# A change to a kernel

A Trainium2 kernel in raw Bass. Each change is traced through the code before it is run; then its result is given, and at the end why.

## The inputs

From the reference program:

~~~python
D_MODEL = 1024
BATCH = 1
SEQ = 512
DEPTH = 1
DEC_BATCH = 8
DEC_SEQ = 8
PAST_LEN = 256
PAGE_SIZE = 128
D_A = 512
CONV_W = 31
N_HEADS = 8
N_KV = 2
GROUP = N_HEADS // N_KV
HEAD_DIM = 64
D_ATT = N_HEADS * HEAD_DIM
N_IDX_HEADS = 4
D_IDX = 64
TOPK_MAX = 256
N_BUCKETS = 32
MAX_DIST = 128
Q_BLOCK = 128
D_C = 512
N_CGROUPS = 8
CHUNK = 128
N_EXPERTS = 16
N_GROUPS = 4
EXPERTS_PER_GROUP = N_EXPERTS // N_GROUPS
TOP_K_EXPERTS = 2
D_EXPERT = 512
ALPHA = (2 * DEPTH) ** 0.25
BETA = (8 * DEPTH) ** -0.25
LN_EPS = 1e-5
SPLIT_SIZES = [2 * D_A, D_ATT, N_KV * HEAD_DIM, N_KV * HEAD_DIM, N_IDX_HEADS * D_IDX, D_IDX, N_IDX_HEADS, 2 * D_C, 3 * D_MODEL]
SPLIT_OFFSETS = [int(o) for o in np.cumsum(SPLIT_SIZES)[:-1]]
D_IN = int(sum(SPLIT_SIZES))
kernel_name = "hybrid_conv_dsa_gmlp_moe_step"
~~~

The reference program's inputs, by name, type and shape:

~~~text
x_prompt: float32 [1, 512, 1024]
x_sample: float32 [8, 8, 1024]
cache_k: float32 [1, 20, 128, 2, 64]
cache_v: float32 [1, 20, 128, 2, 64]
cache_kidx: float32 [1, 20, 128, 64]
state_conv: float32 [1, 8, 30, 512]
page_table: int32 [8, 2]
c_prompt: float32 [1, 1024]
c_sample: float32 [8, 1024]
w_ada: float32 [1, 1024, 6144]
b_ada: float32 [1, 6144]
w_in: float32 [1, 1024, 6212]
b_in: float32 [1, 6212]
conv_k: float32 [1, 31, 512]
conv_b: float32 [1, 512]
lnA_g: float32 [1, 512]
lnA_b: float32 [1, 512]
lnC_g: float32 [1, 512]
lnC_b: float32 [1, 512]
w_s: float32 [1, 8, 128, 128]
b_s: float32 [1, 8, 128]
w_pa: float32 [1, 512, 1024]
w_pb: float32 [1, 512, 1024]
w_pc: float32 [1, 512, 1024]
w_o: float32 [1, 1024, 1024]
ln1_g: float32 [1, 1024]
ln1_b: float32 [1, 1024]
ln2_g: float32 [1, 1024]
ln2_b: float32 [1, 1024]
rel_table: float32 [32, 8]
w_router: float32 [1024, 16]
router_bias: float32 [16]
w_e_gate: float32 [1, 16, 1024, 512]
w_e_up: float32 [1, 16, 1024, 512]
w_e_down: float32 [1, 16, 512, 1024]
~~~

## The kernel

This version passes the check below. Parts that the changes do not touch are left out, as marked.

~~~python
import math
from contextlib import ExitStack
import numpy as np
import concourse.bass as bass
from concourse import mybir
F32 = mybir.dt.float32
I32 = mybir.dt.int32
ALU = mybir.AluOpType
ACT = mybir.ActivationFunctionType
AX = mybir.AxisListType
P = 128
D = 1024
KT = D // P
SEQ, NB, ST = 512, 8, 8
NS = NB * ST
NTOK = SEQ + NS
NT = 5
# ... lines 18 to 20 left out
DA, CW = 512, 31
# ... lines 22 to 25 left out
NE, NG, DE = 16, 4, 512
TOPK_P, TOPK_S = 128, 66
ALPHA = 2.0 ** 0.25
EPS = 1e-5
SLEN = 640
TABLE_END = 511
NEG, REPL, SELD = -1e30, -3e38, -2e38
# ... lines 33 to 38 stand in the diff
FIRST = [sum(NB_AT[:i]) for i in range(NE + 1)]
NBLK = FIRST[NE]
MIN_CAP = BLK * min(BLOCKS_OF)
MORE = -(-(NTOK - MIN_CAP) // TS)
TILES = -(-NBLK * BLK // TS)
NOV = 10
NHI = TILES + NOV
FAR_ROWS = TILES * TS
SLOTS = NHI * TS
FAR = 65536.0
C_A, C_AG, C_Q, C_K, C_V, C_QI, C_KI, C_WI, C_U, C_VV, C_G = 0, 512, 1024, 1536, 1664, 1792, 2048, 2112, 2116, 2628, 3140
# ... lines 50 to 56 stand in the diff
SLOT = 4096
GATED_AT = SLOT + SLOT // 2
A_CON = 0
A_RING = K_N
A_MG = A_RING + 3 * SLOT
A_HT = A_MG + 8 * NTOK
# ... lines 63 to 84 left out
A_SM = A_GT + 4 * HALF + 70
# ... lines 86 to 103 left out
A_QM = A_KTS + NB * PAST
A_VP = A_QM + 2 * (NB * P + P)
# ... lines 106 to 112 stand in the diff
A_H2 = A_R + 2 * D
A_H2T = A_H2 + 2 * D
A_RO = A_H2T + D
assert A_VP + 16 * P <= A_QK and A_HOT + 4 * P + 60 <= A_AE and A_RO + 1119 + R_ALL <= A_SM and SLEN <= NT * 512
A_G = A_BC
A_HG = A_G + 2 * D
A_DOWN3 = A_XR
A_HE = A_XR
A_HET = A_HE + 2 * DE
# ... lines 122 to 134 stand in the diff
        plan += [("acc", 2 * g, 0, 6), ("adp", g + 1), ("acc", 2 * g + 1, 0, 3), ("mT", g + 1), ("mod", g + 1), ("acc", 2 * g + 1, 3, 6)]
    plan += [("acc", 6, 0, 6)]
# ... lines 137 to 243 left out
class Steps:
    def __init__(self, eng, sem):
        self.eng, self.sem, self.n = eng, sem, 0
    def done(self, ins):
        ins.then_inc(self.sem, 1)
        self.n += 1
        return self.n
    def need(self, n=None):
        self.eng.wait_ge(self.sem, self.n if n is None else n)
    def link(self, ins):
        self.done(ins)
        self.need()
def build(nc, I, O, con_d, oh_d):
    tab_d = nc.dram_tensor("tables", [8, P, SLEN], F32).ap()
# ... lines 258 to 269 stand in the diff
        v = arena[:, at:at + n]
        if len(dims) == 2:
            v = v.rearrange("p (a b) -> p a b", b=dims[1])
        elif len(dims) == 3:
            v = v.rearrange("p (a b c) -> p a b c", b=dims[1], c=dims[2])
        elif len(dims) == 4:
            v = v.rearrange("p (a b c d) -> p a b c d", b=dims[1], c=dims[2], d=dims[3])
        return v
    con = V(A_CON, K_N)
    ident = con[:, K_ID:K_ID + P]
# ... lines 280 to 290 left out
    UN, VN = V(A_UN, NT, 512), V(A_VN, NT, 512)
    QT, KTT, QIT, KIT = V(A_QK, NC, NTOK), V(A_QK + 4 * NTOK, NTOK), V(A_QK + 5 * NTOK, 2, NTOK), V(A_QK + 7 * NTOK, NTOK)
    WS, BD, VA = V(A_WS, NCG, P), V(A_BD, NCG, NB, ST), V(A_VA, NT, P)
    PAR, PARH = V(A_PAR, NR), V(A_PAR + NR, NR)
# ... lines 295 to 297 left out
    BM, LP, PTT = V(A_BM, 2, 512), V(A_LP, 2, 512), V(A_PT, 2, 512)
    GT, PJ = V(A_GT, 2, HALF), V(A_GT + 2 * HALF, 2, HALF)
    sm = lambda o, n: arena[:, A_SM + o:A_SM + o + n]
    WI, MX8, STAT, MV, RSTD, NEGM, RSUM, RINV = sm(0, 20), sm(20, 8), sm(28, 12), sm(40, 2), sm(42, 1), sm(43, 2), sm(45, 2), sm(47, 2)
    VEPS, HALFN, BS2 = sm(49, 1), sm(50, 1), sm(51, 8)
# ... lines 303 to 318 left out
    X1, XR, R, H2, H2T = V(A_X1, NT, D), V(A_XR, 2, D), V(A_R, 2, D), V(A_H2, 2, D), V(A_H2T, KT, P)
# ... lines 320 to 322 left out
    SBUF_, SRES = V(r0 + 570, NT, 22), V(r0 + 680, NT, 22)
    RB, SUM5, SA, SB_, WGA, WGB = V(r0 + 790, 16), V(r0 + 806, 5), V(r0 + 811, 5), V(r0 + 816, 5), V(r0 + 821, 5), V(r0 + 826, 5)
# ... lines 325 to 349 stand in the diff
             "par": "T", "ck": "T", "ws": "T", "st": "T", "cT": "T", "mT": "T", "xT": "T", "xTs": "T", "kv": "T", "cvp": "T",
             "cvs": "T", "lnA1": "T", "lnA2": "T", "yc": "T", "pt": "T", "kit": "T", "kts": "T", "h2T": "T",
             "bd": "A", "oh": "A", "mix": "A", "dots": "A", "lg": "A", "pv": "A", "rt": "A", "cum": "A", "near": "A", "cnt": "A", "tk": None}
    ring_name = lambda key: "A" if key in EARLY[3:] else kinds[key[0]]
# ... lines 354 to 361 left out
    mm = Banks(banks[0:3], keys_of("M"), sem("mm_full"), [sem(f"mm_free{b}") for b in range(3)])
    tt = Banks(banks[3:5], keys_of("T"), sem("t_full"), [sem(f"t_free{b}") for b in range(2)])
    at = Banks(banks[5:8], keys_of("A"), sem("at_full"), [sem(f"at_free{b}") for b in range(3)])
# ... lines 365 to 375 left out
    whole_ring = arena[:, A_RING:A_RING + 3 * SLOT]
    wslot = lambda k: whole_ring[:, ring_at[k][0]:ring_at[k][0] + SLOT]
    def quarter_tiles(bank):
        return bank.rearrange("p (k n) -> p k n", n=P)
# ... lines 380 to 386 stand in the diff
    def each_further(eng, nov, one):
        with eng.If(nov > 0):
            with eng.Fori(0, NOV // 2) as i:
                for p in range(2):
                    with eng.If(nov > 2 * i + p):
                        one(2 * i + p, i, p)
    named = {}
    def ev(name):
        if name not in named:
            named[name] = sem(name)
        return named[name]
# ... lines 398 to 403 left out
    rows_of = lambda t: P if t < 4 else NS
# ... lines 405 to 505 left out
    def _(sp):
# ... lines 507 to 514 left out
        sp.dma_start(ints[0:1, I_PG:I_PG + 16], I["page_table"].rearrange("b g -> (b g)").unsqueeze(0)).then_inc(ev("page_ids"), 16)
# ... lines 516 to 522 left out
        def load_rows():
# ... lines 524 to 535 left out
            sp.dma_start(BC["lg"], I["ln1_g"].partition_broadcast(P)).then_inc(ev("rows_in"), 16)
            sp.dma_start(BC["lb"], I["ln1_b"].partition_broadcast(P)).then_inc(ev("rows_in"), 16)
        for _, what, n in sp_order:
            if what == "ring":
                if n < 2:
# ... lines 541 to 546 stand in the diff
                    sp.dma_start(W1[:, :, 128:132], w_in_cols(C_WI, C_WI + 4)).then_inc(ev("w132_in"), 16)
                load_weights(sp, n)
            elif what == "pages":
# ... lines 550 to 553 left out
                with sp.Fori(4 * n, 4 * n + 4) as g:
                    page = sp.value_load(ints[0:1, bass.ds(g, 1)], min_val=0, max_val=NPOOL - 1)
                    sp.dma_start(arena[:, bass.ds(g * P + A_KP, P)].rearrange("p (z d) -> p z d", z=2),
                                 I["cache_kidx"][0, bass.ds(page, 1)].rearrange("a s d -> (a s) d").unsqueeze(1).broadcast_to([P, 2, HD])).then_inc(ev("pages_in"), 16)
                    sp.dma_start(arena[:, bass.ds(g * P + A_VP, P)],
                                 I["cache_v"][0, bass.ds(page, 1)].rearrange("a s n d -> (a s) (n d)")).then_inc(ev("pages_in"), 16)
            elif what == "rows":
                load_rows()
            else:
                if n == 0:
                    sp.wait_ge(*tt.full(("kit", 3)))
                with sp.Fori(4 * n, 4 * n + 4) as g:
                    page = sp.value_load(ints[0:1, bass.ds(g, 1)], min_val=0, max_val=NPOOL - 1)
                    sp.dma_start(arena[:, bass.ds(g * P + A_KP, P)],
                                 I["cache_k"][0, bass.ds(page, 1)].rearrange("a s n d -> (a s) (n d)")).then_inc(ev("kpages_in"), 16)
        sp.wait_ge(ev("merged"), 48)
        sp.dma_start(WRT, I["w_router"].rearrange("(k p) e -> p k e", p=P)).then_inc(ev("router_in"), 16)
        sp.dma_start(RCON, con_d[:, K_N:K_ALL]).then_inc(ev("router_in"), 16)
        sp.dma_start(RB, I["router_bias"][0:1, :].partition_broadcast(P)).then_inc(ev("router_in"), 16)
# ... lines 573 to 584 left out
        sp.wait_ge(slot_out, rel[("wo", 1)])
        expert_weights(sp, 1, 3)
# ... lines 587 to 592 stand in the diff
            e = sp.value_load(ints[0:1, I_ORD + TURNS[i]:I_ORD + TURNS[i] + 1], min_val=0, max_val=NE - 1)
            z = 3 * (i % 2)
            sp.wait_ge(ev("hid_full"), FIRST[i - 1])
            if i == 9:
                sp.dma_start(BC2[:, 0, :], mod_d[0:1, 5 * D:6 * D].partition_broadcast(P)).then_inc(ev("rows2_in"), 16)
                sp.dma_start(BC2[0:NS, 1, :], bass.AP(mod_d.tensor, 6 * D + 5 * D, [[6 * D, NB], [0, ST], [1, D]])).then_inc(ev("rows2_in"), 16)
                sp.dma_start(BC2[:, 2, :], I["ln2_g"].partition_broadcast(P)).then_inc(ev("rows2_in"), 16)
                sp.dma_start(BC2[:, 3, :], I["ln2_b"].partition_broadcast(P)).then_inc(ev("rows2_in"), 16)
            expert_weights(sp, e, z)
            expert_weights(sp, e, z + 1)
            if i >= 3:
                sp.wait_ge(ev("dn_full"), FIRST[i - 2])
            else:
                sp.wait_ge(ev("weights_up"), 1)
            expert_down(sp, e, i % 3)
        sp.wait_ge(ev("further_known"), 1)
        nov = sp.value_load(ints[0:1, I_NOV:I_NOV + 1], min_val=0, max_val=NOV)
        def further_weights(s, i, p):
            e = sp.value_load(ints[0:1, bass.ds(s + I_E, 1)], min_val=0, max_val=NE - 1)
            sp.wait_ge(ev("hid_full"), s + (NBLK - 1))
            expert_weights(sp, e, 3 * p)
            expert_weights(sp, e, 3 * p + 1)
# ... lines 615 to 626 stand in the diff
        sp.wait_ge(ev("state_out"), 16)
        sp.wait_ge(ev("newv_out"), 16 * NT)
        sp.wait_ge(ev("vchunk_out"), 16)
    @block.gpsimd
    def _(pool):
        own = Steps(pool, ev("pool_own"))
        own.done(pool.memset(AE[:, :, 0:30], 0.0))
        own.done(pool.memset(HALFN, -0.5))
        def load_bada(n):
            if n >= 6:
                pool.wait_ge(ev("mod_row"), n - 5)
            pool.dma_start(bada_buf(n), I["b_ada"][:, 512 * n:512 * n + 512].partition_broadcast(9)).then_inc(ev(bada_in(n)[0]), 16)
# ... lines 639 to 641 left out
        def rstd(n, t=None):
            rstds[0] += 1
            pool.wait_ge(ev("var_ready"), rstds[0])
            pool.tensor_tensor(RSTD[0:n] if t is None else RSTDT[0:n, t:t + 1], VEPS[0:n], HALFN[0:n], ALU.pow).then_inc(ev("rstd_ready"), 1)
        for key in plan:
# ... lines 647 to 658 stand in the diff
                    for a, b, c in ((0, C_U, 1024), (1024, C_V, 128), (1152, C_WI, 4)):
                        pool.dma_start(BB[:, a:a + c], b_in[:, b:b + c].partition_broadcast(P)).then_inc(ev("biasb"), 16)
                    pool.dma_start(BB[:, 1156:1668], I["lnC_g"].partition_broadcast(P)).then_inc(ev("biasb"), 16)
                    pool.dma_start(BB[:, 1668:2180], I["lnC_b"].partition_broadcast(P)).then_inc(ev("biasb"), 16)
# ... lines 663 to 669 left out
            elif kind == "nat":
# ... lines 671 to 674 left out
                if what == "w":
# ... lines 676 to 678 left out
                    if t < 4:
                        dst = O["new_v_prompt"][0, 0, t * P:t * P + P].rearrange("s n d -> s (n d)")
                    else:
                        dst = O["new_v_sample"][0].rearrange("b s n d -> (b s) (n d)")
                    pool.dma_start(dst, VA[0:rows_of(t), t, :]).then_inc(ev("newv_out"), 16)
# ... lines 684 to 686 left out
                else:
# ... lines 688 to 691 left out
                    if t == 4:
                        pool.wait_ge(ev("v_full"), NT)
                        pool.dma_start(O["new_vchunk_sample"][0].rearrange("b t c -> (b t) c"), VN[0:NS, 4, :]).then_inc(ev("vchunk_out"), 16)
            elif kind == "lnA1":
                rstd(rows_of(key[1]))
            elif kind == "proj":
                _, x, f, h = key
                n = pair_no[(x, f, h)]
# ... lines 700 to 707 stand in the diff
                else:
                    own.link(pool.tensor_tensor(PJ[:, z, :], GT[:, z, :], PJ[:, z, :], ALU.mult))
# ... lines 710 to 726 left out
                    pool.wait_ge(ev("rows_in"), 16 * 9)
                rstd(n, t)
# ... lines 729 to 740 stand in the diff
            with pool.If(nov > s):
# ... lines 742 to 775 stand in the diff
        b_in = I["b_in"][0]
# ... lines 777 to 780 left out
        for n in range(NKV):
            act.dma_start(PRN[R_Q:R_Q + 4, n * HD:n * HD + HD],
                          b_in[C_Q + n * 256:C_Q + n * 256 + 256].rearrange("(c d) -> c d", d=HD)).then_inc(ev("small_in"), 16)
            act.dma_start(PRN[R_KI:R_KI + 1, n * HD:n * HD + HD], b_in[C_KI:C_KI + HD].unsqueeze(0)).then_inc(ev("small_in"), 16)
# ... lines 785 to 787 left out
        act.dma_start(PRN[NR:NR + 16, :], I["b_ada"][0, 0:2 * D].rearrange("(r n) -> r n", n=P)).then_inc(ev("small_in"), 16)
        act.dma_start(CKN[0:CW, :], I["conv_k"][0]).then_inc(ev("convk_in"), 16)
        def exps(u):
            i, c = units[u]
            if i != "s":
                k = P * (i + 1)
                for n in range(NKV):
                    act.wait_ge(ev("logits_up"), 2 * u + n + 1)
                    act.activation(LP[:, n, 0:k], LP[:, n, 0:k], ACT.Exp, bias=NEGM[:, n:n + 1], accum_out=RSUM[:, n:n + 1]).then_inc(ev("exp_done"), 1)
            else:
                act.wait_ge(ev("logits_up"), 32 + u - 15)
                act.activation(LP[:, 0, 0:320], LP[:, 0, 0:320], ACT.Exp, bias=NEGM[:, 0:1], accum_out=RSUM[:, 0:1]).then_inc(ev("exp_done"), 1)
        for key in plan:
# ... lines 801 to 845 left out
            elif kind == "fm" and key[1] != "a":
# ... lines 847 to 858 left out
                else:
                    dst, r = {"q": (QT[:, j], R_Q + j), "k": (KTT, R_K), "ki": (KIT, R_KI), "qi": (QIT[:, j % 2], R_QI + j)}[name]
# ... lines 861 to 878 left out
            elif kind in ("cvp", "cvs"):
                n, dst = (CW - 1, PTT[0:CW - 1, 0, :]) if kind == "cvp" else (NS, PTT[0:NS, 1, :])
# ... lines 881 to 890 left out
            elif kind == "nat":
# ... lines 892 to 898 left out
                else:
                    dst = UN if what == "u" else VN
# ... lines 901 to 906 left out
            elif kind == "lnA2":
# ... lines 908 to 910 left out
                for j in range(NJ):
                    if j == NJ - 1:
                        own.need()
                    last = act.activation(YT["A"][:, j, t * P:t * P + n], tt.tile(key)[:, j * P:j * P + n], ACT.Silu,
                                          bias=PAR[:, R_LB + j:R_LB + j + 1], scale=PAR[:, R_LG + j:R_LG + j + 1])
# ... lines 916 to 934 left out
            elif kind == "h2T":
# ... lines 936 to 941 left out
                act.activation(H2T[:, 4 * h:4 * h + 4, 0:n], src[:, :, 0:n], ACT.Copy).then_inc(tt.free(key), 1)
                if h == 1:
                    act.wait_ge(ev("r_known"), t + 1)
                    act.activation(X1[0:n, t, :], R[0:n, t % 2, :], ACT.Identity, bias=NMRT[0:n, t:t + 1], scale=RSTDT[0:n, t:t + 1]).then_inc(ev("x1_up"), 1)
            elif kind == "rt":
# ... lines 947 to 949 left out
                act.activation(TH[0:n, t, :], at.tile(key)[0:n, 0:NE], ACT.Tanh, scale=0.5).then_inc(at.free(key), 1)
        def rows_up(g, z):
            act.wait_ge(ev("gt_full"), g + 1)
            act.activation(HG[:, z, 0:4, :], quarter_tiles(banks[3]), ACT.Copy).then_inc(ev("gt_a"), 1)
        rows_up(0, 0)
        act.activation(HG[:, 0, 4:8, :], quarter_tiles(banks[4]), ACT.Copy).then_inc(ev("gt_b"), 1)
        for b in range(NBLK + 2):
            if b < NBLK:
                act.wait_ge(ev("hid_full"), b + 1)
                act.activation(HEB[:, b % 3, :], banks[b % 3][:, 0:P], ACT.Silu).then_inc(ev("he_silu"), 1)
            if b in tile_behind:
                g = tile_behind[b]
# ... lines 962 to 995 stand in the diff
        link, done, need = own.link, own.done, own.need
        ts, tt_, stt = dve.tensor_scalar, dve.tensor_tensor, dve.scalar_tensor_tensor
# ... lines 998 to 1001 left out
        def aggregate(n, width):
            stats_n[0] += 1
            link(dve.bn_aggr(MV[0:n], STAT[0:n, 0:width]))
            ts(VEPS[0:n], MV[0:n, 1:2], EPS, None, ALU.add).then_inc(ev("var_ready"), 1)
            dve.wait_ge(ev("var_ready"), stats_n[0])
            dve.wait_ge(ev("rstd_ready"), stats_n[0])
        def conv():
# ... lines 1009 to 1013 left out
            for j in range(NJ):
                ts(ACC[:, j, 0:SEQ], AES[:, j, 0:SEQ], CK[:, j, 0:1], PAR[:, R_CB + j:R_CB + j + 1], ALU.mult, ALU.add).then_inc(conv_n, 1)
            for j in range(NJ):
                ts(acc_s[j], old_s(j, 0), CK[:, j, 0:1], PAR[:, R_CB + j:R_CB + j + 1], ALU.mult, ALU.add).then_inc(conv_n, 1)
# ... lines 1018 to 1092 left out
        def place_tokens(ps):
# ... lines 1094 to 1105 left out
            dve.sem_inc(ev("order_known"), 1)
# ... lines 1107 to 1119 left out
            link(tt_(EQ, SLM, to_all(CAP), ALU.is_gt))
# ... lines 1121 to 1123 left out
            link(stt(EQ, SLM, -FAR, MSK, ALU.add, ALU.mult))
            link(dve.tensor_reduce(SA, EQ, AX.X, ALU.min))
# ... lines 1126 to 1141 stand in the diff
            link(dve.tensor_reduce(SUM5, GATE, AX.X, ALU.add))
            link(dve.reciprocal(SUM5, SUM5))
            link(tt_(GATE, GATE, SUM5.unsqueeze(2).broadcast_to([P, NT, NE]), ALU.mult))
            for s_, w_ in ((SA, WGA), (SB_, WGB)):
                link(tt_(EQ, SLM, s_.unsqueeze(2).broadcast_to([P, NT, NE]), ALU.is_equal))
# ... lines 1147 to 1149 left out
            tt_(OHW, OHW, WGAB.unsqueeze(2).broadcast_to([P, 2 * NT, NHI]), ALU.mult).then_inc(ev("rows_weighted"), 1)
        def further_tiles():
# ... lines 1152 to 1159 left out
            dve.sem_inc(ev("further_known"), 1)
        for key in plan:
# ... lines 1162 to 1218 left out
            elif kind == "fm" and key[1] == "a":
# ... lines 1220 to 1229 left out
                bias = PAR[:, R_A + j:R_A + j + 1]
# ... lines 1231 to 1377 left out
            elif kind == "wo":
# ... lines 1379 to 1405 left out
                if h == 1:
# ... lines 1407 to 1412 left out
                    for z in range(2):
                        c2 = slice(512 * z, 512 * z + 512)
                        stt(h2[:, c2], h2[:, c2], rs, BC["sh" + pick][0:n, c2], ALU.mult, ALU.add).then_inc(ev("h2_ready"), 1)
                    ts(NMRT[0:n, t:t + 1], mean, rs, -1.0, ALU.mult, ALU.mult).then_inc(ev("r_known"), 1)
# ... lines 1417 to 1419 left out
            elif kind == "near":
# ... lines 1421 to 1425 left out
                else:
                    link(tt_(NEAR, NEAR, ps[:, 0:1], ALU.add))
                    link(dve.tensor_copy(ints[:, I_L:I_L + 1], NEAR))
                    dve.sem_inc(ev("first_list"), 1)
                dve.sem_inc(at.free(key), 1)
            if kind == "rt":
                route(key[1])
# ... lines 1433 to 1447 stand in the diff
        def finish_x1(n):
            t = n // 2
            x1 = X1[0:rows_of(t), t, :]
            if n % 2 == 0:
                link(stt(x1, x1, ALPHA, BC["lg"][0:rows_of(t)], ALU.mult, ALU.mult))
            else:
                link(stt(x1, BC["lb"][0:rows_of(t)], ALPHA, x1, ALU.mult, ALU.add))
        for b in range(NBLK + 1):
# ... lines 1456 to 1460 left out
            if b < NBLK:
                dve.wait_ge(ev("he_silu"), b + 1)
                tt_(HEB[:, b % 3, :], HEB[:, b % 3, :], banks[b % 3][:, P:2 * P], ALU.mult).then_inc(ev("he_ready"), 1)
                if 6 <= b < 6 + 2 * NT:
                    if b == 6:
# ... lines 1466 to 1471 stand in the diff
            if b in tile_behind:
                g = tile_behind[b]
                rows_up(g, g % 2)
            if b >= 1:
                dve.wait_ge(ev("flip_full"), b)
                dve.tensor_copy(HETB[:, (b - 1) % 2], banks[5][:, 0:P].rearrange("p (c t) -> p c t", t=BLK)).then_inc(ev("het_up"), 1)
            if b == 2:
                spread_up()
        nov = dve.value_load(ints[0:1, I_NOV:I_NOV + 1], min_val=0, max_val=NOV)
        def further(s, i, p):
            rows_up(s + TILES, far_buf(p))
            dve.wait_ge(ev("he_silu"), s + (NBLK + 1))
            tt_(HE[:, p, :], HE[:, p, :], banks[1], ALU.mult).then_inc(ev("he_ready"), 1)
# ... lines 1485 to 1506 stand in the diff
            for k, (a, b) in enumerate(pairs_):
                last = pe.matmul(out, a, b, start=k == 0, stop=k == len(pairs_) - 1)
            return last
        def flip(out, src):
            return pe.transpose(out, src, ident[0:src.shape[0], 0:src.shape[0]])
# ... lines 1512 to 1541 left out
        for key in plan:
# ... lines 1543 to 1833 left out
            for lk in released:
                if last_use[lk] == pos[key]:
                    pe.wait_ge(ring_of.full_sem, ring_of.at[key] + 1)
                    pe.sem_inc(slot_out, 1)
        def row_list():
            pe.wait_ge(ev("slots_ready"), 1)
            pe.wait_ge(ev("gt_a"), 1)
            group(banks[3][:, 0:NHI], [(OHL[0:rows_of(t), NT * c + t, :], OHH[0:rows_of(t), NT * c + t, :]) for c in range(2) for t in range(NT)]).then_inc(ev("lst_full"), 1)
        def row_weights():
            pe.wait_ge(ev("rows_weighted"), 1)
            pe.wait_ge(ev("gt_b"), 1)
            group(banks[4][:, 0:NHI], [(OHL[0:rows_of(t), NT * c + t, :], OHW[0:rows_of(t), NT * c + t, :]) for c in range(2) for t in range(NT)]).then_inc(ev("wts_full"), 1)
# ... lines 1846 to 1855 stand in the diff
            if positive(g):
                pe.wait_ge(ev("gt_a"), g)
                pe.wait_ge(ev("gt_b"), g)
            for k in range(KT):
                last = pe.transpose(banks[3 + k // 4][:, (k % 4) * P:(k % 4) * P + P], G[:, z, k:D:KT], ident)
            last.then_inc(ev("gt_full"), 1)
        def hidden(b):
# ... lines 1863 to 1875 left out
            last.then_inc(ev("hid_full"), 1)
# ... lines 1877 to 1913 left out
        nov = pe.value_load(ints[0:1, I_NOV:I_NOV + 1], min_val=0, max_val=NOV)
        def further(s, i, p):
# ... lines 1916 to 1935 left out
            group(banks[7], [(HET[:, p, k, :], w[:, k, 512:D]) for k in range(NJ)]).then_inc(ev("dn_full"), 1)
# ... lines 1937 to 1944 left out
def constants():
# ... lines 1946 to 1953 left out
    c[0:ST, K_E8:K_E8 + P] = np.arange(ST)[:, None] == f % ST
    c[:, K_BLK:K_BLK + NB] = row // ST == np.arange(NB)[None, :]
    c[:, K_KEY:K_KEY + NE] = -np.arange(NE)[None, :] + 1e6 * np.maximum(2 - np.arange(NE), 0)
    c[:, K_NUM:K_NUM + NE] = np.arange(NE)
    c[:, K_BASE:K_BASE + NE] = [BLK * FIRST[TURNS.index(r)] - 1 for r in range(NE)]
# ... lines 1959 to 1964 stand in the diff
    c[:, K_N + R_LO:] = np.arange(TS) - TS
    return c
INPUTS = ["x_prompt", "x_sample", "cache_k", "cache_v", "cache_kidx", "state_conv", "page_table", "c_prompt", "c_sample",
          "w_ada", "b_ada", "w_in", "b_in", "conv_k", "conv_b", "lnA_g", "lnA_b", "lnC_g", "lnC_b", "w_s", "b_s",
          "w_pa", "w_pb", "w_pc", "w_o", "ln1_g", "ln1_b", "ln2_g", "ln2_b", "rel_table", "w_router", "router_bias",
# ... lines 1970 to 1975 left out
def kernel(**inputs):
# ... lines 1977 to 1979 left out
    arrays, I, O = {}, {}, {}
    for name in INPUTS:
# ... lines 1982 to 1985 left out
        I[name] = nc.dram_tensor("in_" + name, a.shape, mybir.dt.from_np(a.dtype), kind="ExternalInput").ap()
    for name, a in (("constants", constants()), ("buckets", buckets())):
        arrays[name] = a
        I[name] = nc.dram_tensor(name, a.shape, F32, kind="ExternalInput").ap()
    for name, shape in OUTPUTS:
        O[name] = nc.dram_tensor(name, shape, F32, kind="ExternalOutput").ap()
# ... lines 1992 to 1994 left out
~~~

## The check

Each version is built for the chip and then run in the instruction-level simulator with its race detector on. The run must end, and the outputs must be finite and agree with the reference within bounds. A version can fail by a data race, a semaphore race, a deadlock, NaN or inf, wrong values, a read of memory that it has not written, or a refusal by the build. The simulator fills memory that was never written with NaN and refuses most reads of bytes that still belong to an earlier tile. The race detector takes semaphore waits and drains, with what follows from them, as order. Queue order serves between TensorE's matmuls and transposes, except in the row-tile case below; on another engine it does not order a compute instruction's write after an earlier compute instruction's read, whatever the distance. It also counts as data races, when nothing orders them, two engines on one PSUM bank and 32-partition quadrant, reads included; two matmuls from different row tiles of one tiling mode into one bank and quadrant; and two Pool instructions in which different Q7 cores both read or both write the same 16 partitions, the cores being counted from each operand's start partition. A wait on an engine's compute instruction covers its earlier compute instructions. Most reads of SBUF or PSUM bytes last written under another tensor's name are refused, padding included.

## Change 1, to the kernel above

~~~diff
--- before.py
+++ after.py
@@ -33,6 +33,7 @@
 BIG = 1e30
 TS = 128
 BLK = 32
+YRS = 4
 TURNS = [0, 1, 2, 11, 3, 12, 4, 13, 5, 6, 7, 8, 14, 9, 10, 15]
 BLOCKS_OF = [3, 3, 5, 5, 4, 4, 3, 3, 3, 3, 3, 2, 2, 2, 2, 2]
 NB_AT = [BLOCKS_OF[r] for r in TURNS]
@@ -50,7 +51,7 @@
 D_IN = 6212
 NW = 132
 R_A, R_Q, R_K, R_QI, R_KI, R_G, R_CB, R_LG, R_LB, R_BS, NR = 0, 8, 12, 13, 15, 16, 40, 44, 48, 52, 60
-K_ID, K_PEN, K_TRI, K_ONE, K_PENS, K_E8, K_BLK, K_KEY, K_NUM, K_BASE, K_CAP, K_TOK, K_STEP, K_N = 0, 128, 256, 384, 512, 576, 704, 712, 728, 744, 760, 776, 784, 794
+K_ID, K_PEN, K_TRI, K_ONE, K_PENS, K_E8, K_BLK, K_KEY, K_NUM, K_BASE, K_CAP, K_TOK, K_STEP, K_DEST, K_LEFT, K_QTR, K_N = 0, 128, 256, 384, 512, 576, 704, 712, 728, 744, 760, 776, 784, 794, 804, 805, 806
 R_LT, R_THR, R_HI, R_LO = 0, NE * NE, NE * NE + MORE, NE * NE + MORE + NHI + 1
 R_ALL = R_LO + TS
 K_ALL = K_N + R_ALL
@@ -106,7 +107,7 @@
 A_RING2 = A_HT
 A_BC = A_AE
 A_X1 = A_BC + 8 * D
-assert 2 * NT * 23 + 732 <= D
+assert 2 * NT * 23 + 784 <= D
 A_HOT = A_RING2 + 3 * SLOT
 A_XR = A_X1 + NT * D
 A_R = A_XR + 2 * D
@@ -122,13 +123,14 @@
 A_Y = A_HET + 2 * DE
 assert A_Y + 2 * D <= A_DOWN3 + SLOT
 A_YR = A_MG
-A_HEB = A_YR + 2 * max(BLOCKS_OF) * 256
+A_HEB = A_YR + YRS * 256
 A_HETB = A_HEB + 3 * P
 assert A_HETB + 2 * P <= A_MG + 4 * D
 A_GA = A_RING2
 A_BC2 = A_HG + 2 * D
 assert A_BC2 + 4 * D <= A_X1
-A_O = A_H2
+A_O = A_RING
+assert NT * D <= 2 * SLOT
 def make_plan():
     plan = [("cT",), ("adp", 0), ("par",), ("mT", 0)] + [("xT", f) for f in range(KT)] + [("xTs",), ("mod", 0)]
     for g in range(3):
@@ -258,12 +260,12 @@
     row_d = nc.dram_tensor("table_rows", [8, SLEN], F32).ap()
     mod_d = nc.dram_tensor("mod", [9, 6 * D], F32).ap()
     h2_d = nc.dram_tensor("h2", [NTOK, D], F32).ap()
-    y_d = nc.dram_tensor("expert_rows", [SLOTS, D], F32).ap()
+    y_d = nc.dram_tensor("expert_rows", [2 * SLEN + P, D], F32).ap()
     with ExitStack() as ctx:
         build_in(nc, ctx, I, O, con_d, oh_d, row_d, tab_d, mod_d, h2_d, y_d)
 def build_in(nc, ctx, I, O, con_d, oh_d, row_d, tab_d, mod_d, h2_d, y_d):
     arena = ctx.enter_context(nc.sbuf_tensor("arena", [P, A_END], F32))
-    ints = ctx.enter_context(nc.sbuf_tensor("ints", [P, 96], I32))
+    ints = ctx.enter_context(nc.sbuf_tensor("ints", [P, 160], I32))
     sem = lambda name: ctx.enter_context(nc.semaphore(name))
     def V(at, *dims):
         n = int(np.prod(dims))
@@ -325,25 +327,25 @@
     SLM, EQ = V(r0 + 831, NT, NE), V(r0 + 911, NT, NE)
     WRT = V(r0 + 991, KT, NE)
     CNT, OVER, BEFORE, TEXP = sm(92, 16), sm(108, 16), sm(124, 16), sm(140, 16)
-    TOTAL, NMEAN, SQUARES, RSTD2 = sm(28, 5), sm(33, 5), sm(62, 5), sm(67, 5)
+    TOTAL, NMEAN, SQUARES, RSTD2, EPSN = sm(28, 5), sm(33, 5), sm(62, 5), sm(67, 5), sm(38, 1)
     RCON = V(r0 + 1119, R_ALL)
     OHL, GE, OHH = V(A_XR, 2 * NT, TS), V(A_XR + 2 * NT * TS, 2 * NT, NHI + 1), V(A_XR + 2 * NT * (TS + NHI + 1), 2 * NT, NHI)
     SAB, HIS = V(r0 + 811, 2 * NT), V(A_XR + 2 * NT * (TS + 2 * NHI + 1), 2 * NT)
     CMP, CMP2 = V(A_H2T, NE, NE), V(A_H2T + 256, NE, NE)
     KEY, NUM, BASE, CAP, ORD = (V(A_H2T + 512 + 16 * k, NE) for k in range(5))
-    ZERO = V(A_MG + 4 * D, 512)
-    WSL, WBLK, OHW = V(A_H2T + 640, NHI), V(A_H2T + 672, 4 * TILES), V(A_H2T + 732, 2 * NT, NHI)
+    WSD, WBLK, OHW = V(A_H2T + 640, 2, NHI), V(A_H2T + 692, 4 * TILES), V(A_H2T + 784, 2 * NT, NHI)
+    WSL, DST, LIST, LTMP, DBLK = WSD[:, 0, :], WSD[:, 1, :], V(A_H2T, NHI), V(A_H2T + 32, NHI), V(A_H2T + 64, 4 * TILES)
     WGAB = V(r0 + 821, 2 * NT)
     HOT, SUMM = V(A_HOT, 2, 2, P), V(A_HOT + 4 * P, 3, NE)
     AT01, OK01, NEAR = V(A_HOT + 4 * P + 48, 2), V(A_HOT + 4 * P + 50, 2), V(A_HOT + 4 * P + 52, 1)
     RSTDT, NMRT = sm(0, 5), sm(5, 5)
     GMK = sm(62, 20)
     GM8 = sm(84, 8)
-    I_PG, I_SA, I_SB, I_L, I_NOV, I_E, I_ORD = 0, 16, 21, 26, 52, 54, 64
+    I_PG, I_L, I_NOV, I_E, I_ORD, I_FAR, I_DEST = 0, 26, 52, 54, 64, 80, 90
     G, HG, HE, HET, YO = V(A_G, 2, D), V(A_HG, 2, KT, P), V(A_HE, 2, DE), V(A_HET, 2, 4, P), V(A_Y, 2, D)
-    YR, HEB, HETB = V(A_YR, 2, max(BLOCKS_OF), 256), V(A_HEB, 3, P), V(A_HETB, 2, 4, BLK)
+    YR, HEB, HETB = V(A_YR, YRS, 256), V(A_HEB, 3, P), V(A_HETB, 2, 4, BLK)
     gate_up = [arena[:, a:a + 2 * SLOT].rearrange("p (z k n) -> p z k n", z=2, k=KT) for a in (A_RING2, A_RING)]
-    GAT, BC2, OUT = V(A_GA, NT, D), V(A_BC2, 4, D), V(A_O, 2, D)
+    GAT, BC2, OUT = V(A_GA, NT, D), V(A_BC2, 4, D), V(A_O, NT, D)
     banks = [ctx.enter_context(nc.psum_tensor(f"bank{b}", [P, 512], F32))[:, :] for b in range(8)]
     plan = full_plan()
     kinds = {"mod": None, "acc": None, "adp": "T", "ada": "M", "fm": "M", "nat": "M", "gate": "M", "proj": "M", "wo": "M",
@@ -380,7 +382,9 @@
     def positive(x):
         return type(x) is not int or x > 0
     turn_of = [i for i in range(NE) for _ in range(NB_AT[i])]
-    STORED = [16 * sum(NB_AT[i % 2:i + 1:2]) for i in range(NE)]
+    stored = lambda d: (ev(f"yo_out{d % YRS}"), 16 * (d // YRS + 1))
+    far_stored = lambda i, p: (ev(f"yo_out{p}"), i * 16 + stored(max(d for d in range(NBLK) if d % YRS == p))[1])
+    stored_by = lambda n: [stored(max(d for d in range(n) if d % YRS == z)) for z in range(YRS)]
     tile_behind = {max(4 * g - 2, 3): g for g in range(1, TILES)}
     far_buf = lambda p: (p + TILES) % 2
     far_had = lambda p: (TILES + 1 - far_buf(p)) // 2
@@ -541,6 +545,7 @@
                     continue
                 if n == 3:
                     sp.wait_ge(ev("table_rows"), 16)
+                    sp.dma_start(O["y_prompt"][0, 0:3 * P, :], I["ln2_b"].partition_broadcast(3 * P)).then_inc(ev("y_based"), 16)
                     sp.dma_start(tab_d, row_d.unsqueeze(1).broadcast_to([8, P, SLEN])).then_inc(ev("table_out"), 16)
                     sp.dma_start(O["new_conv_sample"][0, :, 0:CW - 1 - ST, :], I["state_conv"][0, :, ST:CW - 1, :]).then_inc(ev("state_out"), 16)
                     sp.dma_start(W1[:, :, 0:128], w_in_cols(C_V, C_V + 128)).then_inc(ev("w132_in"), 16)
@@ -587,6 +592,7 @@
         expert_weights(sp, 1, 4)
         sp.wait_ge(ev("h2_ready"), 2 * NT)
         sp.dma_start(h2_d[SEQ:NTOK, :], H2[0:NS, 0, :]).then_inc(ev("h2_out0"), 16)
+        sp.wait_ge(ev("rows_gathered0"), 16)
         expert_down(sp, 1, 1)
         sp.wait_ge(ev("order_known"), 1)
         for i in range(2, NE):
@@ -615,12 +621,23 @@
             sp.wait_ge(ev("dn_full"), s + (NBLK - 1))
             expert_down(sp, e, 1 - p)
         each_further(sp, nov, further_weights)
+        sp.wait_ge(ev("hid_full"), FIRST[NE - 1])
+        for done_ in stored_by(FIRST[NE - 1]):
+            sp.wait_ge(*done_)
+        with sp.If(nov > 0):
+            for done_ in stored_by(NBLK):
+                sp.wait_ge(*done_)
+        for s in range(NOV):
+            with sp.If(nov > s):
+                sp.wait_ge(*far_stored(s // 2 + 1, s % 2))
         for t in range(NT):
-            sp.wait_ge(ev("out_ready"), t + 1)
+            sp.dma_start(GAT[0:rows_of(t), t, :], y_d[t * P:t * P + rows_of(t), :]).then_inc(ev(f"first_in{t}"), 16)
+        for t in (3, 4):
+            sp.wait_ge(ev("out_ready"), t - 2)
             dst = O["y_prompt"][0, t * P:t * P + P, :] if t < 4 else O["y_sample"].rearrange("b t f -> (b t) f")
-            sp.dma_start(dst, GAT[0:rows_of(t), t, :]).then_inc(ev(f"y_stored{t % 2}"), 16)
-        sp.wait_ge(ev("y_stored0"), 16 * 3)
-        sp.wait_ge(ev("y_stored1"), 16 * 2)
+            sp.dma_start(dst, OUT[0:rows_of(t), t, :]).then_inc(ev("y_stored"), 16)
+        sp.wait_ge(ev("y_added"), 16 * 3)
+        sp.wait_ge(ev("y_stored"), 16 * 2)
         sp.wait_ge(ev("kv_out0"), 32 * 3)
         sp.wait_ge(ev("kv_out1"), 32 * 2)
         sp.wait_ge(ev("cv_out"), 16 * (1 + NB))
@@ -647,12 +664,6 @@
             kind = key[0]
             if kind == "ada":
                 n = key[1]
-                if n == 8:
-                    own.link(pool.memset(ZERO, 0.0))
-                    pool.dma_start(y_d[FAR_ROWS:SLOTS].rearrange("(p n) (h d) -> p (n h) d", p=P, d=512),
-                                   ZERO.unsqueeze(1).broadcast_to([P, NOV * TS * 2 // P, 512])).then_inc(ev("far_zeroed"), 16)
-                    pool.dma_start(y_d[NBLK * BLK:FAR_ROWS].rearrange("p (h d) -> p h d", d=512),
-                                   ZERO[0:FAR_ROWS - NBLK * BLK].unsqueeze(1).broadcast_to([FAR_ROWS - NBLK * BLK, 2, 512])).then_inc(ev("far_zeroed"), 16)
                 if n == 4:
                     pool.wait_ge(*tt.full(("adp", 3)))
                     b_in = I["b_in"]
@@ -700,8 +711,6 @@
                 z, cols = n % 2, slice(h * HALF, h * HALF + HALF)
                 pool.wait_ge(*mm.taken(("gate", x, f, h)))
                 own.link(pool.tensor_scalar(GT[:, z, :], GT[:, z, :], 1.0, None, ALU.add))
-                if (x, f, h) == ("A", KT - 1, 0):
-                    pool.wait_ge(ev("far_zeroed"), 32)
                 pool.wait_ge(*mm.taken(key))
                 if x == "A":
                     pool.tensor_tensor(MG[:, f, cols], GT[:, z, :], PJ[:, z, :], ALU.mult).then_inc(ev("merged"), 1)
@@ -729,12 +738,23 @@
         pool.wait_ge(ev("first_list"), 1)
         pool.wait_ge(ev("h2_out0"), 16 * 3)
         pool.wait_ge(ev("h2_out1"), 16 * 2)
-        for g in range(TILES):
+        def gather(g):
             if g == 1:
                 pool.wait_ge(ev("list_int"), 1)
             if g >= 2:
                 pool.wait_ge(ev("gt_full"), g - 1)
             pool.indirect_dma_start(G[:, g % 2, :], None, h2_d, bass.IndirectOffsetOnAxis(ints[:, I_L + g:I_L + g + 1], 0)).then_inc(ev(f"rows_gathered{g % 2}"), 16)
+        gather(0)
+        gather(1)
+        quarters = y_d.rearrange("r (c f) -> (r c) f", c=4)
+        for d in range(NBLK):
+            if d == 0:
+                pool.wait_ge(ev("weights_up"), 1)
+            for g in range(2, TILES):
+                if d == max(4 * g - 10, 1):
+                    gather(g)
+            pool.wait_ge(ev("yo_up"), d + 1)
+            pool.indirect_dma_start(quarters, bass.IndirectOffsetOnAxis(ints[:, I_DEST + d:I_DEST + d + 1], 0), YR[:, d % YRS, :], None).then_inc(stored(d)[0], 16)
         pool.wait_ge(ev("further_known"), 1)
         nov = pool.value_load(ints[0:1, I_NOV:I_NOV + 1], min_val=0, max_val=NOV)
         for s in range(NOV):
@@ -742,34 +762,25 @@
                 pool.wait_ge(ev("gt_full"), TILES + s - 1)
                 z, c = far_buf(s % 2), I_L + TILES + s
                 pool.indirect_dma_start(G[:, z, :], None, h2_d, bass.IndirectOffsetOnAxis(ints[:, c:c + 1], 0)).then_inc(ev(f"rows_gathered{z}"), 16)
-        pool.wait_ge(ev("yo_out0"), STORED[14])
-        pool.wait_ge(ev("yo_out1"), STORED[13])
-        with pool.If(nov > 0):
-            pool.wait_ge(ev("yo_out1"), STORED[15])
-        for s in range(NOV):
-            with pool.If(nov > s):
-                pool.wait_ge(ev(f"yo_out{s % 2}"), STORED[14 + s % 2] + 16 * (s // 2 + 1))
-        def first_rows(t):
-            n = rows_of(t)
-            pool.indirect_dma_start(GAT[0:n, t, :], None, y_d,
-                                    bass.IndirectOffsetOnAxis(ints[0:n, I_SA + t:I_SA + t + 1], 0)).then_inc(ev(f"first_in{t}"), 16)
-        def second_rows(t):
-            n = rows_of(t)
-            if t == 0:
-                pool.wait_ge(ev("yo_out1"), STORED[15])
-            pool.wait_ge(ev(f"first_in{t}"), 16)
-            pool.indirect_dma_start(GAT[0:n, t, :], None, y_d, bass.IndirectOffsetOnAxis(ints[0:n, I_SB + t:I_SB + t + 1], 0),
-                                    compute_op=ALU.add).then_inc(ev(f"pair_in{t}"), 16)
-        for t in range(NT + 2):
-            if t < NT:
-                first_rows(t)
-            if t >= 2:
-                second_rows(t - 2)
+                pool.wait_ge(ev("yo_up"), NBLK + s + 1)
+                c = I_FAR + s
+                pool.indirect_dma_start(y_d, bass.IndirectOffsetOnAxis(ints[:, c:c + 1], 0), YO[:, s % 2, :], None).then_inc(ev(f"yo_out{s % 2}"), 16)
+        for done_ in stored_by(NBLK):
+            pool.wait_ge(*done_)
         for t in range(NT):
             n = rows_of(t)
-            pool.wait_ge(ev("last_squares"), t + 1)
-            own.link(pool.tensor_scalar(RSTD2[0:n, t:t + 1], SQUARES[0:n, t:t + 1], 1.0 / D, EPS, ALU.mult, ALU.add))
-            pool.tensor_tensor(RSTD2[0:n, t:t + 1], RSTD2[0:n, t:t + 1], HALFN[0:n], ALU.pow).then_inc(ev("last_rstd"), 1)
+            pool.wait_ge(ev(f"first_in{t}"), 16)
+            pool.dma_start(GAT[0:n, t, :], y_d[SLEN + t * P:SLEN + t * P + n, :], accum_op=ALU.add).then_inc(ev(f"pair_in{t}"), 16)
+        for t in range(NT + 1):
+            if t < NT:
+                n = rows_of(t)
+                pool.wait_ge(ev("last_var"), t + 1)
+                pool.tensor_tensor(RSTD2[0:n, t:t + 1], SQUARES[0:n, t:t + 1], HALFN[0:n], ALU.pow).then_inc(ev("last_rstd"), 1)
+            if 1 <= t <= 3:
+                if t == 1:
+                    pool.wait_ge(ev("y_based"), 16)
+                pool.wait_ge(ev("scaled"), t)
+                pool.dma_start(O["y_prompt"][0, t * P - P:t * P, :], OUT[:, t - 1, :], accum_op=ALU.add).then_inc(ev("y_added"), 16)
     @block.scalar
     def _(act):
         own = Steps(act, ev("act_own"))
@@ -962,34 +973,34 @@
                 rows_up(g, g % 2)
             d = b - 2
             if d >= 0:
-                i = turn_of[d]
                 act.wait_ge(ev("dn_full"), d + 1)
-                if i >= 2 and d == FIRST[i]:
-                    act.wait_ge(ev(f"yo_out{i % 2}"), STORED[i - 2])
+                if d >= YRS:
+                    act.wait_ge(*stored(d - YRS))
                 if d == 0:
                     act.wait_ge(ev("weights_up"), 1)
-                y = YR[:, i % 2, d - FIRST[i], :]
-                act.activation(y, banks[6 + d % 2][:, 0:256], ACT.Copy, scale=WBLK[:, d:d + 1]).then_inc(ev("yo_up"), 1)
-                act.wait_ge(ev("yo_up"), d + 1)
-                act.dma_start(bass.AP(y_d.tensor, d * BLK * D, [[256, 4], [D, BLK], [1, 256]]), y).then_inc(ev(f"yo_out{i % 2}"), 16)
+                act.activation(YR[:, d % YRS, :], banks[6 + d % 2][:, 0:256], ACT.Copy, scale=WBLK[:, d:d + 1]).then_inc(ev("yo_up"), 1)
         nov = act.value_load(ints[0:1, I_NOV:I_NOV + 1], min_val=0, max_val=NOV)
         def further(s, i, p):
             rows_up(s + TILES, far_buf(p))
             act.wait_ge(ev("hid_full"), s + (NBLK + 1))
             act.activation(HE[:, p, :], banks[0], ACT.Silu).then_inc(ev("he_silu"), 1)
-            act.wait_ge(ev("far_zeroed"), 32)
             act.wait_ge(ev("dn_full"), s + (NBLK + 1))
-            act.wait_ge(ev(f"yo_out{p}"), 16 * i + STORED[14 + p])
+            act.wait_ge(*far_stored(i, p))
             w = WSL[:, bass.ds(s + TILES, 1)]
             own.done(act.activation(YO[:, p, 0:512], banks[6], ACT.Copy, scale=w))
             act.activation(YO[:, p, 512:D], banks[7], ACT.Copy, scale=w).then_inc(ev("yo_up"), 1)
-            act.wait_ge(ev("yo_up"), s + (NBLK + 1))
-            act.dma_start(y_d[bass.ds(s * TS + FAR_ROWS, TS), :], YO[:, p, :]).then_inc(ev(f"yo_out{p}"), 16)
         each_further(act, nov, further)
         for t in range(NT):
             n = rows_of(t)
             act.wait_ge(ev("row_mean"), t + 1)
-            act.activation(G[0:n, t % 2, :], GAT[0:n, t, :], ACT.Square, bias=NMEAN[0:n, t:t + 1], accum_out=SQUARES[0:n, t:t + 1]).then_inc(ev("last_squares"), 1)
+            act.activation(G[0:n, t % 2, :], GAT[0:n, t, :], ACT.Square, bias=NMEAN[0:n, t:t + 1], scale=1.0 / 32, accum_out=SQUARES[0:n, t:t + 1]).then_inc(ev("last_squares"), 1)
+            act.wait_ge(ev("last_squares"), t + 1)
+            act.activation(SQUARES[0:n, t:t + 1], SQUARES[0:n, t:t + 1], ACT.Identity, bias=EPSN[0:n]).then_inc(ev("last_var"), 1)
+            if 1 <= t <= 3:
+                z = OUT[:, t - 1, :]
+                act.wait_ge(ev("last_rstd"), t)
+                act.wait_ge(ev("less_mean"), t)
+                act.activation(z, z, ACT.Copy, scale=RSTD2[:, t - 1:t]).then_inc(ev("scaled"), 1)
     @block.vector
     def _(dve):
         own = Steps(dve, ev("dve_own"))
@@ -1126,16 +1137,12 @@
             link(ts(SA, SA, FAR, None, ALU.add))
             link(tt_(SLM, SLM, MSK, ALU.mult))
             link(dve.tensor_reduce(SB_, SLM, AX.X, ALU.max))
-            done(dve.tensor_copy(ints[:, I_SA:I_SA + NT], SA))
-            link(dve.tensor_copy(ints[:, I_SB:I_SB + NT], SB_))
             link(tt_(GE, SAB.unsqueeze(2).broadcast_to([P, 2 * NT, NHI + 1]), RCON[:, R_HI:R_LO].unsqueeze(1).broadcast_to([P, 2 * NT, NHI + 1]), ALU.is_ge))
             link(dve.tensor_reduce(HIS, GE, AX.X, ALU.add))
             link(stt(HIS, HIS, -float(TS), SAB, ALU.mult, ALU.add))
             done(tt_(OHH, GE[:, :, 0:NHI], GE[:, :, 1:NHI + 1], ALU.subtract))
             link(tt_(OHL, HIS.unsqueeze(2).broadcast_to([P, 2 * NT, TS]), RCON[:, R_LO:].unsqueeze(1).broadcast_to([P, 2 * NT, TS]), ALU.is_equal))
-            tokens = con[:, K_TOK:K_TOK + NT].unsqueeze(2).broadcast_to([P, NT, NHI])
-            done(tt_(OHH[:, 0:NT], OHH[:, 0:NT], tokens, ALU.mult))
-            link(tt_(OHH[:, NT:2 * NT], OHH[:, NT:2 * NT], tokens, ALU.mult))
+            link(tt_(OHH, OHH, con[:, K_DEST:K_DEST + 2 * NT].unsqueeze(2).broadcast_to([P, 2 * NT, NHI]), ALU.mult))
             dve.sem_inc(ev("slots_ready"), 1)
         def weigh_rows():
             link(tt_(GATE, TH, MSK, ALU.mult))
@@ -1433,15 +1440,26 @@
         place_tokens(at.tile(("cnt",)))
         def list_up():
             dve.wait_ge(ev("lst_full"), 1)
-            link(dve.tensor_copy(ints[:, I_L + 1:I_L + NHI], banks[3][:, 1:NHI]))
+            link(dve.tensor_copy(LIST, banks[3][:, 0:NHI]))
+            link(ts(LTMP, LIST, SLEN + 0.5, -float(SLEN), ALU.is_gt, ALU.mult))
+            link(stt(LTMP, LIST, -1.0, LTMP, ALU.add, ALU.add))
+            link(ts(LTMP, LTMP, 0.0, None, ALU.max))
+            link(dve.tensor_copy(ints[:, I_L + 1:I_L + NHI], LTMP[:, 1:NHI]))
             dve.sem_inc(ev("list_int"), 1)
+            link(ts(LTMP, LIST, 0.0, con[:, K_LEFT:K_LEFT + 1], ALU.is_equal, ALU.mult))
+            link(stt(DST, LIST, -1.0, LTMP, ALU.add, ALU.add))
+            link(dve.tensor_copy(ints[:, I_FAR:I_FAR + NOV], DST[:, TILES:NHI]))
+            dve.sem_inc(ev("places_known"), 1)
             further_tiles()
         def weights_up():
             dve.wait_ge(ev("wts_full"), 1)
             dve.tensor_copy(WSL, banks[4][:, 0:NHI]).then_inc(ev("rows_weights"), 1)
         def spread_up():
             dve.wait_ge(ev("spread_full"), 1)
-            dve.tensor_copy(WBLK.rearrange("p (g q) -> p q g", q=4), banks[3][:, 64:64 + 4 * TILES].rearrange("p (q g) -> p q g", q=4)).then_inc(ev("weights_up"), 1)
+            both = banks[3][:, 64:64 + 8 * TILES].rearrange("p (q z g) -> p z q g", q=4, z=2)
+            done(dve.tensor_copy(WBLK.rearrange("p (g q) -> p q g", q=4), both[:, 0]))
+            link(ts(DBLK.rearrange("p (g q) -> p q g", q=4), both[:, 1], 4.0, con[:, K_QTR:K_QTR + 1], ALU.mult, ALU.add))
+            dve.tensor_copy(ints[:, I_DEST:I_DEST + 4 * TILES], DBLK).then_inc(ev("weights_up"), 1)
         def rows_up(g, z):
             dve.wait_ge(ev("gt_full"), g + 1)
             dve.tensor_copy(HG[:, z, 4:8, :], quarter_tiles(banks[4])).then_inc(ev("gt_b"), 1)
@@ -1466,6 +1484,7 @@
                         dve.wait_ge(ev("x1_up"), NT)
                     finish_x1(b - 6)
                 if b == NBLK - 6:
+                    done(dve.memset(EPSN, EPS))
                     dve.wait_ge(ev("rows2_in"), 64)
                     done(ts(BC2[:, 0, :], BC2[:, 0, :], 1.0, None, ALU.add))
                     link(ts(BC2[0:NS, 1, :], BC2[0:NS, 1, :], 1.0, None, ALU.add))
@@ -1485,22 +1504,20 @@
             dve.wait_ge(ev("flip_full"), s + (NBLK + 1))
             dve.tensor_copy(HET[:, p, :, :], quarter_tiles(banks[5])).then_inc(ev("het_up"), 1)
         each_further(dve, nov, further)
-        for t in range(NT + 1):
-            if t < NT:
-                n, a, m = rows_of(t), GAT[0:rows_of(t), t, :], NMEAN[0:rows_of(t), t:t + 1]
-                dve.wait_ge(ev(f"pair_in{t}"), 16)
-                link(tt_(a, a, BC2[0:n, 0 if t < 4 else 1, :], ALU.mult))
-                link(dve.tensor_tensor_reduce(out=a, in0=a, in1=X1[0:n, t, :], scale=1.0, scalar=0.0, op0=ALU.add, op1=ALU.add,
-                                              accum_out=TOTAL[0:n, t:t + 1]))
-                ts(m, TOTAL[0:n, t:t + 1], -1.0 / D, None, ALU.mult).then_inc(ev("row_mean"), 1)
-                dve.wait_ge(ev("row_mean"), t + 1)
-                done(stt(OUT[0:n, t % 2, :], a, m, BC2[0:n, 2, :], ALU.add, ALU.mult))
-            if t >= 1:
-                d = t - 1
-                n = rows_of(d)
-                need(own.n - (1 if t < NT else 0))
-                dve.wait_ge(ev("last_rstd"), d + 1)
-                stt(GAT[0:n, d, :], OUT[0:n, d % 2, :], RSTD2[0:n, d:d + 1], BC2[0:n, 3, :], ALU.mult, ALU.add).then_inc(ev("out_ready"), 1)
+        for t in range(NT):
+            n, a, m = rows_of(t), GAT[0:rows_of(t), t, :], TOTAL[0:rows_of(t), t:t + 1]
+            dve.wait_ge(ev(f"pair_in{t}"), 16)
+            link(tt_(a, a, BC2[0:n, 0 if t < 4 else 1, :], ALU.mult))
+            link(dve.tensor_tensor_reduce(out=a, in0=a, in1=X1[0:n, t, :], scale=1.0, scalar=0.0, op0=ALU.add, op1=ALU.add, accum_out=m))
+            ts(NMEAN[0:n, t:t + 1], m, -1.0 / (32 * D), None, ALU.mult).then_inc(ev("row_mean"), 1)
+            link(ts(m, m, -1.0 / D, None, ALU.mult))
+            stt(OUT[0:n, t, :], a, m, BC2[0:n, 2, :], ALU.add, ALU.mult).then_inc(ev("less_mean"), 1)
+        for t in (3, 4):
+            n = rows_of(t)
+            dve.wait_ge(ev("less_mean"), t + 1)
+            dve.wait_ge(ev("last_rstd"), t + 1)
+            z = OUT[0:n, t, :]
+            stt(z, z, RSTD2[0:n, t:t + 1], BC2[0:n, 3, :], ALU.mult, ALU.add).then_inc(ev("out_ready"), 1)
     @block.tensor
     def _(pe):
         def group(out, pairs_):
@@ -1846,10 +1863,11 @@
         def spread():
             pe.wait_ge(ev("rows_weights"), 1)
             pe.wait_ge(ev("list_int"), 1)
+            pe.wait_ge(ev("places_known"), 1)
             for q in range(4):
                 for c in range(4):
-                    last = pe.matmul(banks[3][BLK * c:BLK * c + BLK, 64 + q * TILES:64 + q * TILES + TILES], ident[:, q * BLK:q * BLK + BLK], WSL[:, 0:TILES],
-                                     start=True, stop=True)
+                    out = banks[3][BLK * c:BLK * c + BLK, 64 + 2 * q * TILES:64 + 2 * (q + 1) * TILES].rearrange("p (z g) -> p z g", z=2)
+                    last = pe.matmul(out, ident[:, q * BLK:q * BLK + BLK], WSD[:, :, 0:TILES], start=True, stop=True)
             last.then_inc(ev("spread_full"), 1)
         def gathered(g, z, had):
             pe.wait_ge(ev(f"rows_gathered{z}"), had)
@@ -1959,6 +1977,9 @@
     c[:, K_CAP:K_CAP + NE] = [BLK * n for n in BLOCKS_OF]
     c[:, K_TOK:K_TOK + NT] = p + P * np.arange(NT)[None, :]
     c[:, K_STEP:K_STEP + NOV] = np.arange(NOV)[None, :]
+    c[:, K_DEST:K_DEST + 2 * NT] = p + P * np.arange(2 * NT)[None, :] + 1
+    c[:, K_LEFT:K_LEFT + 1] = p + 2 * SLEN + 1
+    c[:, K_QTR:K_QTR + 1] = p // BLK
     c[:, K_N + R_LT:K_N + R_THR] = (np.arange(NE)[:, None] > np.arange(NE)[None, :]).reshape(1, -1)
     c[:, K_N + R_THR:K_N + R_HI] = TS * np.arange(MORE)
     c[:, K_N + R_HI:K_N + R_LO] = TS * np.arange(NHI + 1)
~~~

### Trace

1. Diff inventory, in order.
- YRS=4; K_DEST, K_LEFT and K_QTR added, K_N 794→806.
- Assert on A_H2T packing; YR becomes 4 slots; OUT moves to A_RING with 5 tiles.
- y_d becomes [1408, 1024]; ints grows to 160 columns.
- Views EPSN, WSD/DST, LIST, LTMP, DBLK; indices I_FAR=80, I_DEST=90.
- Helpers `stored`, `far_stored`, `stored_by` over yo_out0..3.
- SP: y_prompt base write, wait on rows_gathered0, plain first-row loads, new output waits.
- Pool: zeroing removed, gathers interleaved with scatters, plain accumulate, rstd tail, y_added.
- ACT: store DMAs removed, variance step, `scaled`.
- DVE: OHH by K_DEST, list_up, spread_up, EPSN, rewritten last loop.
- PE: spread of two columns; constants filled.

2. Sizes. NBLK = 49, TILES = 13, NHI = 23. In H2T's 1024 floats: WSD 640..685, WBLK 692..743, OHW 784..1013; DBLK 64..115 and LIST/LTMP lie below. ints: I_FAR 80..89, I_DEST 90..141, under 160. YR+HEB+HETB take 1024+384+256 = 1664 floats, inside 4096. SBUF grows by 48 + 256 bytes; the total cannot be formed from the printed lines.

3. Are the destinations right? OHH is multiplied by `p + 128*j + 1`, so a first choice gives token+1 and a second gives token+641. An empty slot gives 0. `LTMP` subtracts 640 above 640.5, then 1, and is clamped at 0: a valid h2 row. DST is the row, or for an empty slot p+1280, at most 1407. y_d has 1408 rows, so nothing leaves it.

4. Spread. `64 + 26*q` holds 13 weights, then 13 places; the read `(q z g)` matches. DBLK is 4*row + p//32, the same quarter as the partition group c in YR. PE waits rows_weights, list_int and places_known, so WSD is written. The column tiles share one row tile, and each matmul is its own group. `weights_up` is raised by the last DVE copy, behind a link that covers both PSUM reads.

5. Do padding rows collide? Block d's padding rows are 1280 + 32*(d%4) + r. Blocks d and d+4 share them, but ACT waits `stored(d - YRS)` before writing the YR slot and raising yo_up, and Pool scatters after yo_up. Ordered. Within one scatter the rows are distinct.

6. Further tiles: every one sends padding to 1280+p. For s=0 ACT waits only yo_out0 (block 48); for s=1 only yo_out1 (block 45). No wait names the counts of blocks 46 and 47, nor that of tile s=0 before tile s=1. Such a collision needs nov > 0, which depends on the data.

7. Does interleaving the gathers deadlock? gather(2) is issued at d=1, after yo_up 1; gather(3) at d=2; gather(4) at d=6; gather(12) at d=38. PE's transpose of tile g waits gt_a ≥ g, raised by ACT at b = 4g-6 (b=3 for g=2), when ACT has given yo_up at least 4g-8 for g≥3, and 1 for g=2. Pool needs 4g-10, or 1 and 2 for g=2,3. Pool's gt_full wait in gather(g) concerns tile g-2, already transposed by then. No cycle shows; PE's exact loop is left out.

8. SP's first loads. FIRST[15] = 47, so hid_full ≥ 47 frees A_RING2 from expert turn 14. stored_by(47) covers blocks 0..46. Blocks 47 and 48 belong to the last turn and hold only second choices unless the other choice overflowed; then nov > 0 and all stores are awaited. Their scatter writes rows 640 and above, disjoint from the loads.

9. Pool's accumulate waits stored_by(49) and first_in. OUT in A_RING (5120 floats, in the first two slots) is written after pair_in, which follows all hidden blocks. y_prompt rows 0..383 hold ln2_b, awaited through y_based, before the adding DMAs. Accumulate on Pool's queue is where the Trainium skill's DMA page puts it.

10. Variance. NMEAN = -TOTAL/32768 and scale 1/32 give (a-mean)/32; the sum of squares is the variance, since 32² = 1024. EPSN (column 38) sits beside NMEAN 33..37; its memset is covered by later links before row_mean. `last_squares` is awaited before the in-place Identity. Values are right.

11. Tail handshake. Pool at t=1 does rstd(1), then waits scaled 1; ACT gives it after last_var 2, last_rstd 1 and less_mean 1. No circle. SP waits out_ready 1 and 2, y_added 48 and y_stored 32, matching the counts.

12. DVE's last loop, t=0. `link(dve.tensor_tensor_reduce(... accum_out=m))` writes TOTAL[:,0] and is awaited. Then `ts(NMEAN[0:n, t:t + 1], m, -1.0 / (32 * D), ...).then_inc(ev("row_mean"), 1)` reads TOTAL[:,0]. The very next instruction, `link(ts(m, m, -1.0 / D, None, ALU.mult))`, writes TOTAL[:,0] in place. Is there a wait between? The old `dve.wait_ge(ev("row_mean"), t + 1)` is removed. row_mean is not the own semaphore, and link waits only after its instruction has been issued. ACT waits row_mean, but nothing returns from ACT to DVE here.

13. Could queue order close it? The check gives that order only to TensorE; on DVE a write after an earlier read needs a wait or drain. The Trainium skill's VectorE page describes a pipeline flush between operations and warns that it is not a data-visibility fence. The pair overlaps on 128 partitions (64 at t = 4) of one column, for every t and any input. It stays open.

14. The rest of the loop. The stt reads m after its link and writes OUT[t], a fresh tile. ACT's Square and the stt both only read a. The trailing t=3,4 operations wait less_mean 4 and 5 and last_rstd.

15. Weighing. The unordered read and overwrite of TOTAL in the final DVE loop occurs on every schedule. The padding collision in step 6 needs overflow. No earlier build fault or deadlock shows, and the arithmetic looks right. The forecast is a data race reported on the TOTAL column.

Verdict before the run: it fails with a data race (chance of passing: 7 in 100).

### Result

The version passed the check. It also gave the right result on a Trainium2 chip.

## Why change 1 passed

A near version failed with a semaphore race:

~~~text
SemaphoreRace: SP (I-904) increments semaphore 177:y_stored from 48 to 64 and is not ordered after Pool (I-11167)'s wait for it >= 48, which can be met by Pool (I-1773) (incremented it to 16), Pool (I-1777) (incremented it to 32), Pool (I-1781) (incremented it to 48) and also by Pool (I-1777) (incremented it to 32), Pool (I-1781) (incremented it to 48) and this update: on hardware the wait may pass after either.
~~~

From that version to this one:

~~~diff
--- before.py
+++ after.py
@@ -637,5 +637,6 @@
             dst = O["y_prompt"][0, t * P:t * P + P, :] if t < 4 else O["y_sample"].rearrange("b t f -> (b t) f")
             sp.dma_start(dst, OUT[0:rows_of(t), t, :]).then_inc(ev("y_stored"), 16)
-        sp.wait_ge(ev("y_stored"), 16 * NT)
+        sp.wait_ge(ev("y_added"), 16 * 3)
+        sp.wait_ge(ev("y_stored"), 16 * 2)
         sp.wait_ge(ev("kv_out0"), 32 * 3)
         sp.wait_ge(ev("kv_out1"), 32 * 2)
@@ -780,5 +781,5 @@
                     pool.wait_ge(ev("y_based"), 16)
                 pool.wait_ge(ev("scaled"), t)
-                pool.dma_start(O["y_prompt"][0, t * P - P:t * P, :], OUT[:, t - 1, :], accum_op=ALU.add).then_inc(ev("y_stored"), 16)
+                pool.dma_start(O["y_prompt"][0, t * P - P:t * P, :], OUT[:, t - 1, :], accum_op=ALU.add).then_inc(ev("y_added"), 16)
     @block.scalar
     def _(act):
~~~

The easiest place to break is the shared ending of the output. SP stores tiles 3 and 4 plainly, and Pool adds tiles 0 to 2 onto `y_prompt` rows preset from `ln2_b`. Neither engine's stores are ordered against the other's.

In the near version all five stores raised `y_stored`. The message names three Pool increments, to 16, 32 and 48, and a Pool wait for at least 48. SP's increment from 48 to 64 was ordered neither after that wait nor after the Pool increments that it counted, so two Pool increments with SP's could also reach 48. That wait is not among the printed lines.

The rule behind the message: an increment that a wait did not count must be ordered after that wait, or after the increments that it counted. Here Pool's DMAs raise `y_added`, and SP waits `16 * 3` on it. SP's own two raise `y_stored`, with `16 * 2`. Each count needs every increment of its semaphore.

Around this, `y_based` precedes the first add, and `scaled` precedes each read of OUT by Pool's adds.

The in-place `ts(m, m, -1.0 / D, None, ALU.mult)` after the NMEAN read has no printed wait between, yet the run reported nothing. Why the detector accepts it is not shown. The chip result was right. Likely the later instruction cannot write before the earlier one-column read is consumed.

The trace in hindsight. The forecast was wrong. Step 15, resting on steps 12 and 13, called `link(ts(m, m, -1.0 / D, None, ALU.mult))` a race that occurs on every schedule. The missing wait is real in the print, and the stated check would count it, but the run refutes the certainty. Step 13 leaned on the VectorE warning about visibility, whose measured cases are reads after writes. This is a write after a read, and the same page says that the next op starts after the pipe empties unless it is not held; by that page's model this one is not held, so the flush does not settle it either.

Step 6 left its collision half followed. The shared rows begin at 1280, while the loads end at row 575 and at `SLEN + t * P + n`, 1216 at most, so no output reads them. Whether the run took nov > 0 is not shown.

For the final stores, step 11 only matched totals. It did not ask which increments could meet each wait, the question that separates this version from its neighbour. The separate names `y_added` and `y_stored` show the answer.

To carry over. When output stores are split between two engines' DMAs, check for each semaphore that every increment a wait does not count is ordered after that wait or after the increments it counts, besides checking the total. Before ranking a same-engine in-place write after a one-column read, like this one, as certain, keep it apart from the measured read-after-write hazard.
